# A change to a kernel

A Trainium2 kernel in raw Bass. Each change is traced through the code before it is run; then its result is given, and at the end why.

## The inputs

From the reference program:

~~~python
D_MODEL = 1024
BATCH = 1
SEQ = 512
DEPTH = 1
DEC_BATCH = 1
DEC_SEQ = 256
PAST_LEN = 128
A_HEADS = 4
A_HD = 64
A_VD = 2 * A_HD
A_ROT = A_HD // 4
A_THETA = 500000.0
Q_BLOCK = 128
R_HEADS = 4
R_DK = 64
R_DV = 2 * R_DK
R_CHUNK = 128
R_THETA = 10000.0
N_GROUPS = 4
EXPERTS_PER_GROUP = 8
N_EXPERTS = N_GROUPS * EXPERTS_PER_GROUP
TOP_K = 2
D_EXPERT = 512
EXPERT_BLOCK = 256
EPS = 1e-6
A_QK_W = A_HEADS * 2 * A_HD
A_V_W = A_HEADS * A_VD
R_QK_W = R_HEADS * R_DK
R_V_W = R_HEADS * R_DV
IN_WIDTHS = (A_QK_W, A_QK_W, A_V_W, R_QK_W, R_QK_W, R_V_W, R_V_W, D_MODEL, D_MODEL)
D_IN = sum(IN_WIDTHS)
kernel_name = 'hybrid_diffattn_retention_hmoe'
_drawn_inputs = setup_inputs
def setup_inputs(seed: int = 0) -> dict:
    key = jax.random.key(seed)
    ks = jax.random.split(key, 24)
    f32 = jnp.float32
    def nrm(k, shape, scale):
        return jax.random.normal(k, shape, f32) * scale
    base_decay = jnp.log(-jnp.log1p(-(2.0 ** (-5.0 - jnp.arange(R_HEADS, dtype=f32)))))
    return {
        'x_prompt': nrm(ks[0], (BATCH, SEQ, D_MODEL), 1.0),
        'x_sample': nrm(ks[1], (DEC_BATCH, DEC_SEQ, D_MODEL), 1.0),
        'attn_norm_g': 1.0 + nrm(ks[2], (DEPTH, D_MODEL), 0.02),
        'w_in': nrm(ks[3], (DEPTH, D_MODEL, D_IN), D_MODEL ** -0.5),
        'lam_q1': nrm(ks[4], (DEPTH, A_HD), 0.1),
        'lam_k1': nrm(ks[5], (DEPTH, A_HD), 0.1),
        'lam_q2': nrm(ks[6], (DEPTH, A_HD), 0.1),
        'lam_k2': nrm(ks[7], (DEPTH, A_HD), 0.1),
        'subln_g': 1.0 + nrm(ks[8], (DEPTH, A_VD), 0.02),
        'ret_decay_f': base_decay[None, :] + nrm(ks[9], (DEPTH, R_HEADS), 0.05),
        'ret_decay_b': base_decay[None, :] + nrm(ks[10], (DEPTH, R_HEADS), 0.05),
        'w_pa': nrm(ks[11], (DEPTH, A_V_W, D_MODEL), A_V_W ** -0.5),
        'w_pb': nrm(ks[12], (DEPTH, R_V_W, D_MODEL), R_V_W ** -0.5),
        'w_out': nrm(ks[13], (DEPTH, D_MODEL, D_MODEL), D_MODEL ** -0.5),
        'ffn_norm_g': 1.0 + nrm(ks[14], (DEPTH, D_MODEL), 0.02),
        'w_rg': nrm(ks[15], (DEPTH, D_MODEL, N_GROUPS), D_MODEL ** -0.5),
        'b_rg': nrm(ks[16], (DEPTH, N_GROUPS), 0.01),
        'w_re': nrm(ks[17], (DEPTH, N_GROUPS, D_MODEL, EXPERTS_PER_GROUP), D_MODEL ** -0.5),
        'b_re': nrm(ks[18], (DEPTH, N_GROUPS, EXPERTS_PER_GROUP), 0.01),
        'w1': nrm(ks[19], (DEPTH, N_EXPERTS, D_MODEL, D_EXPERT), D_MODEL ** -0.5),
        'w3': nrm(ks[20], (DEPTH, N_EXPERTS, D_MODEL, D_EXPERT), D_MODEL ** -0.5),
        'w2': nrm(ks[21], (DEPTH, N_EXPERTS, D_EXPERT, D_MODEL), D_EXPERT ** -0.5),
        'final_norm_g': 1.0 + nrm(ks[22], (D_MODEL,), 0.02),
    }
def setup_inputs(seed=0):
    import zlib
    import numpy as np
    out = dict(_drawn_inputs(seed))
    spreads = {}
    factors = {'subln_g': 2.948,
     'b_rg': 15.713,
     'b_re': 7.74,
     'final_norm_g': 22.544,
     'ffn_norm_g': 2.703}
    for name, (base, spread) in spreads.items():
        noise = np.random.default_rng([zlib.crc32(name.encode()), seed]).standard_normal(out[name].shape)
        drawn = base * np.exp(spread * noise) if base else spread * noise
        out[name] = jnp.asarray(drawn.astype(out[name].dtype))
    for name, factor in factors.items():
        out[name] = (out[name] * factor).astype(out[name].dtype)
    return out
~~~

## The kernel

This version passes the check below. Parts that the changes do not touch are left out, as marked.

~~~python
from contextlib import ExitStack
import concourse.bass as bass
from concourse import mybir
F32 = mybir.dt.float32
F32R = mybir.dt.float32r
I32 = mybir.dt.int32
U32 = mybir.dt.uint32
ALU = mybir.AluOpType
ACT = mybir.ActivationFunctionType
AX = mybir.AxisListType
P = 128
D = 1024
KC = D // P
SEQS = (512, 256)
T = sum(SEQS)
NT = T // P
H = 4
HD = 64
VD = 128
D_IN = 5120
NCH = D_IN // 512
C_Q, C_V, C_R, C_VR, C_GR, C_GA, C_GB = 0, 1024, 1536, 2048, 2560, 3072, 4096
# ... lines 23 to 33 stand in the diff
RELW = 7 * P
PIECE = 2048
RAWS = 6
HLS = 4
ZP = 2 * NCH
PP = 8
PRE = ZP + PP
P_HI = (3, 0, 1, 2)
P_LO = (0, 1, 2, 3)
# ... lines 43 to 50 stand in the diff
def constants():
    import numpy as np
    t = np.zeros((P, NCST), np.float32)
    def put(name, v):
        a, b = _c[name]
        t[:, a:b] = v
# ... lines 57 to 60 left out
    put("rel", np.arange(RELW)[None, :] - 3 * P - i[:, None])
    for rot, theta, cn, sn in ((16, 500000.0, "cosA", "sinA"), (64, 10000.0, "cosR", "sinR")):
        inv = np.float32(theta) ** (-np.arange(0, rot, 2, dtype=np.float32) / np.float32(rot))
        inv = inv.astype(np.float32)
        ang = (np.arange(512, dtype=np.float32)[:, None] * inv[None, :]).astype(np.float32)
        for f, n in ((np.cos, cn), (np.sin, sn)):
# ... lines 67 to 78 stand in the diff
    ctx = ExitStack()
    base = (nc.sbuf_base + 63) // 64 * 64
    RAW_O, HL_O, D_O, E_O = 0, 48 * KB, 112 * KB, 160 * KB
    def at(name, off, shape, dt=F32):
        return nc.alloc_sbuf_tensor_at(name, shape, dt, offset=base + off)
    raw = [at(f"raw{s}", RAW_O + s * 8 * KB, [P, PIECE]) for s in range(RAWS)]
    whi = [at(f"whi{s}", HL_O + s * 8 * KB, [P, PIECE], F32R) for s in range(HLS)]
    wlo = [at(f"wlo{s}", HL_O + (HLS + s) * 8 * KB, [P, PIECE], F32R) for s in range(HLS)]
# ... lines 87 to 93 left out
    CST_O = E_O
    cst = at("cst", CST_O, [P, NCST])
    W_O = CST_O + (NCST * 4 + 63) // 64 * 64
    off = [W_O]
    def small(name, shape, dt=F32):
        n = 4
        for s in shape[1:]:
            n *= s
        t = at(name, off[0], shape, dt)
        off[0] += (n + 31) // 32 * 32
        return t
# ... lines 105 to 114 left out
    rc = small("rc", [P, 2, 2])
    gates = small("gates", [P, 2, NT])
    slotf = small("slotf", [P, 2, NT])
    sloti = small("sloti", [P, 2, NT], U32)
    idxt = small("idxt", [P, NB + 1], I32)
# ... lines 120 to 126 stand in the diff
    sdum = small("sdum", [P, 1])
    F_O = off[0]
    FREE = 212800 - F_O
    assert FREE >= 36 * KB + 2400, FREE
    xin = at("xin", F_O, [P, NT, D])
# ... lines 132 to 134 left out
    zrow = at("zrow", F_O + 36 * KB, [P, 256])
# ... lines 136 to 168 left out
    t2 = at("t2", D_O + 5 * KB, [P, NT, NE])
    Ab = at("Ab", D_O + 6 * KB, [P, NT, NE])
    nov = at("nov", D_O + 7 * KB, [P, NE])
    run = at("run", D_O + 7 * KB + 128, [P, 2, NE // 2 + NE])
    first = at("first", D_O + 7 * KB + 512, [P, NE])
    last_row = at("last_row", D_O + 7 * KB + 640, [P, NE])
# ... lines 175 to 192 stand in the diff
    fj = [at(f"fj{s}", HL_O + (7 + s) * 4 * KB, [P, D]) for s in range(2)]
    ps = [ctx.enter_context(nc.psum_tensor(f"ps{i}", [P, 512], F32)) for i in range(8)]
    def C(name):
        a, b = _c[name]
        return cst[:, a:b]
# ... lines 198 to 203 stand in the diff
    with ctx:
        s_cst = sem("s_cst")
        s_par = sem("s_par")
        s_x = [sem(f"s_xt{t}") for t in range(NT)]
# ... lines 208 to 214 stand in the diff
        s_rstd1 = sem("s_rstd1")
        s_xs = sem("s_xs")
        s_nT = sem("s_nT")
# ... lines 218 to 265 left out
        s_w = sem("s_w")
        s_x2 = sem("s_x2")
        s_rp = sem("s_rp")
        s_sq2 = sem("s_sq2")
        s_rr = sem("s_rr")
        s_rst = [sem(f"s_rst{s}") for s in range(2)]
# ... lines 272 to 278 left out
        s_bc = sem("s_bc")
        s_br = sem("s_br")
        s_tb = sem("s_tb")
# ... lines 282 to 299 stand in the diff
        s_md = sem("s_md")
        s_zr = sem("s_zr")
        s_g1 = [sem(f"s_g1{t}") for t in range(NT)]
# ... lines 303 to 311 left out
        x_tiles = [A["x_prompt"][0, t * P:(t + 1) * P, :] for t in range(4)] + \
                  [A["x_sample"][0, t * P:(t + 1) * P, :] for t in range(2)]
        o_tiles = [A["y_prompt"][0, t * P:(t + 1) * P, :] for t in range(4)] + \
                  [A["y_sample"][0, t * P:(t + 1) * P, :] for t in range(2)]
# ... lines 316 to 332 stand in the diff
        SEQ_NT = (4, 2)
        ITS = [(s, h, qt) for s in range(2) for h in range(H) for qt in range(SEQ_NT[s])]
        def rotary(eng, link, v, half, cs, sn, tmp):
            groups = v.shape[1]
            x1, x2_ = v[:, :, 0:half], v[:, :, half:2 * half]
# ... lines 338 to 346 left out
        def _(sp):
            for t in range(2):
                sp.dma_start(xin[:, t, :], x_tiles[t]).then_inc(s_x[t], 16)
            sp.dma_start(cst[:, :], A["consts"]).then_inc(s_cst, 16)
            sp.dma_start(gn1[:, :], A["attn_norm_g"][0].rearrange("(p c) -> p c", c=KC)).then_inc(s_par, 16)
            sp.dma_start(gsub[:, :], A["subln_g"][0].rearrange("(p c) -> p c", c=1)).then_inc(s_par, 16)
            sp.dma_start(decay[:, 0:4], A["ret_decay_f"].partition_broadcast(P)[:, 0, :]).then_inc(s_par, 16)
            sp.dma_start(decay[:, 4:8], A["ret_decay_b"].partition_broadcast(P)[:, 0, :]).then_inc(s_par, 16)
            for k, n in enumerate(("lam_q1", "lam_k1", "lam_q2", "lam_k2")):
                sp.dma_start(lamr[:, k, :], A[n].partition_broadcast(P)[:, 0, :]).then_inc(s_par, 16)
            def z_piece(i, j):
                c = bass.ds(i * 1024 + (j // 2) * 512, 512)
                sp.dma_start(raw[j][:, :].rearrange("p (c n) -> p c n", n=512),
                             w_in[:, 4 * (j % 2):4 * (j % 2) + 4, c]).then_inc(s_raw[j], 16)
# ... lines 361 to 367 left out
            def z_pieces(i):
                for j in range(4):
                    sp.wait_ge(s_lo, 4 * i + (j - 3))
# ... lines 371 to 373 left out
            def z_rows(s, dst, c0, n, done):
                t0, nt = SEQ_T0[s], SEQ_NT[s]
                rows = z_d[t0 * P:(t0 + nt) * P, :].rearrange("(t p) n -> p t n", p=P)
                sp.dma_start(dst[s][:, :, :], rows[:, :, c0:c0 + n]).then_inc(done[s], 16)
# ... lines 378 to 382 left out
            sp.wait_ge(s_zmm, NCH * NT)
# ... lines 384 to 386 left out
            sp.wait_ge(s_lo, ZP)
# ... lines 388 to 392 left out
            def p_piece(p):
                slot = (3 + p) % RAWS
                dst = raw[slot][:, :].rearrange("p (c n) -> p c n", n=512)
                if p < 4:
                    src = w_pab[p % 2][:, :, (p // 2) * 512:(p // 2) * 512 + 512]
                else:
                    q = p - 4
                    src = w_out[:, 4 * (q % 2):4 * (q % 2) + 4, (q // 2) * 512:(q // 2) * 512 + 512]
                sp.dma_start(dst, src).then_inc(s_raw[slot], 16)
# ... lines 402 to 408 left out
            for k in range(4):
                sp.wait_ge(s_zst[k], 16 * NCH * NT // 4)
# ... lines 411 to 424 left out
            for k in range(3, 2 * NT):
                gate_half(k)
                if k in (4, 6):
                    p = 4 + k // 2
# ... lines 429 to 435 stand in the diff
                sp.dma_start(wrt[:, :, NG + g * EPG:NG + (g + 1) * EPG],
                             A["w_re"][0, g].rearrange("(p c) e -> p c e", c=KC)).then_inc(s_rp, 16)
            sp.dma_start(brt[:, 0:NG], A["b_rg"].partition_broadcast(P)[:, 0, :]).then_inc(s_rp, 16)
            sp.dma_start(brt[:, NG:NG + NE],
                         A["b_re"].rearrange("a g e -> a (g e)").partition_broadcast(P)[:, 0, :]).then_inc(s_rp, 16)
            for t in range(NT):
                if t == 0:
                    sp.wait_ge(s_mgd, 2 * NT)
# ... lines 444 to 459 stand in the diff
                if t < 3:
                    sp.wait_ge(s_yf, t + 1)
                else:
# ... lines 463 to 466 left out
        def _(pe):
            def split_mm(out, ah, al, bh, bl, first, last):
                pe.matmul(out, ah, bh, start=first, stop=False)
                pe.matmul(out, ah, bl, start=False, stop=False)
                return pe.matmul(out, al, bh, start=False, stop=last)
# ... lines 472 to 484 left out
            def z_chunk(i, m):
                for t in range(NT):
# ... lines 487 to 493 left out
                    for j in range(2):
                        s = 2 * m + j
                        if t == 0:
                            pe.wait_ge(s_lo, 4 * i + (s + 1))
# ... lines 498 to 502 left out
                        if t == NT - 1 and j == 0:
                            mm.then_inc(s_pe, 1)
# ... lines 505 to 512 left out
            def to_columns(s):
                for g in range(12):
# ... lines 515 to 519 left out
                    for t in range(SEQ_NT[s]):
                        src = zqk[s][:, t, g * P:(g + 1) * P] if g < 8 else zr[s][:, t, (g - 8) * P:(g - 7) * P]
# ... lines 522 to 541 left out
            def attend(s, i0):
                nt = SEQ_NT[s]
                S = nt * P
# ... lines 545 to 617 left out
            for n in range(4 * NT):
# ... lines 619 to 627 left out
                if t == 0:
                    pe.wait_ge(s_lo, ZP + m + 1)
# ... lines 630 to 662 left out
            for t in range(NT):
# ... lines 664 to 666 left out
                for n in range(2):
                    if t >= 1:
                        pe.wait_ge(s_x2, 2 * t + n - 1)
                    for j in range(2):
                        p = 2 * n + j
                        if t == 0:
                            pe.wait_ge(s_lo, ZP + 4 + p + 1)
# ... lines 674 to 679 left out
                        if t == NT - 1 and j == 0:
                            mm.then_inc(s_pe, 1)
                    mm.then_inc(s_w, 1)
# ... lines 683 to 690 left out
            pe.matmul(ps[3][:, 0:NT * NE], C("tri"), picked, start=True, stop=False, skip_group_check=True)
            for u in range(1, NT + 1):
                mm = pe.matmul(ps[3][:, u * NE:(NT + 1) * NE], C("ones"), picked[:, 0:(NT + 1 - u) * NE],
# ... lines 694 to 763 stand in the diff
                act.wait_ge(s_raw[slot_raw], 16 * use)
                if freed is not None:
                    act.wait_ge(*freed)
                act.activation(ehi[slot][:, :], raw[slot_raw][:, :], ACT.Copy).then_inc(s_hi, 1)
# ... lines 768 to 777 left out
            def input_hi(t):
                for n in (2 * t, 2 * t + 1):
                    act.wait_ge(s_ntc, n + 1)
                    act.activation(xTh[:, 4 * (n % 2):4 * (n % 2) + 4, t * P:(t + 1) * P],
                                   junk[:, (n % 2) * 512:(n % 2 + 1) * 512].rearrange("p (c k) -> p c k", k=P),
                                   ACT.Copy).then_inc(s_nth, 1)
# ... lines 784 to 804 left out
            def z_out(i, m, t):
# ... lines 806 to 810 left out
                act.activation(zst[k][:, :], ps[k][:, :], ACT.Copy).then_inc(s_zev, 1)
            def z_step(i, last=False):
                first = isinstance(i, int) and i == 0
# ... lines 814 to 830 left out
            def columns_out(s):
                S = SEQ_NT[s] * P
# ... lines 833 to 845 left out
            def attend(s, i0):
                nt = SEQ_NT[s]
                S = nt * P
                i1 = i0 + H * nt
                def exps(n):
# ... lines 851 to 853 left out
                    for c in range(2):
                        src = ps[2 * (n % 2) + c][:, 0:S] if s == 0 else ps[n % 2][:, c * S:(c + 1) * S]
# ... lines 856 to 868 left out
                for n in range(i0, i1):
                    if n + 1 < i1:
                        exps(n + 1)
                    if n == 2:
                        for q in range(2):
                            act.wait_ge(s_zlv[q], 16 * 3)
                            act.activation(silu[q][:, :, :], zgr[q][:, :, :], ACT.Sigmoid).then_inc(s_sg, 1)
# ... lines 876 to 882 left out
                    act.activation(attT[n % 2][:, 0:S], ps[4][:, 0:S], ACT.Copy).then_inc(s_aTc, 1)
# ... lines 884 to 910 left out
            def gate(k):
                act.wait_ge(s_gl[k % 2], 16 * (k // 2 + 1))
                act.activation(gat[k % 2][:, :, :], gat[k % 2][:, :, :], ACT.Sigmoid).then_inc(s_sgm, 1)
# ... lines 914 to 928 left out
            merge_hi(3)
            for k in range(4, 2 * NT):
                gate(k)
# ... lines 932 to 939 stand in the diff
                    act.wait_ge(s_mT, n + 1)
                    if t >= 2:
                        act.wait_ge(s_w, 2 * (t - 1))
                    act.activation(mTh[t % 2][:, 4 * j:4 * j + 4, :].rearrange("p c k -> p (c k)"),
                                   ps[4 + n % 2][:, :], ACT.Copy).then_inc(s_mTh, 1)
            def route_copy(t):
                for j in range(2):
# ... lines 947 to 949 left out
                    act.activation(rT[:, 4 * j:4 * j + 4, :].rearrange("p c k -> p (c k)"),
                                   ps[j][:, :], ACT.Copy).then_inc(s_rTc, 1)
# ... lines 952 to 954 left out
            for t in range(NT):
# ... lines 956 to 959 left out
                act.wait_ge(s_x2, 2 * t + 2)
                if t >= 2:
                    act.wait_ge(s_rst[t % 2], 16 * (t // 2))
# ... lines 963 to 1015 stand in the diff
                    act.wait_ge(s_sq3, t - 1)
                act.activation(fj[t % 2][:, :], x2[:, t, :], ACT.Square, accum_out=ssq[:, t:t + 1]).then_inc(s_sq3, 1)
                for u in {3: (0, 1), NT - 1: (2,)}.get(t, ()):
# ... lines 1019 to 1021 left out
        def _(dve):
            n_link = [0]
            def link(ins):
                n_link[0] += 1
                ins.then_inc(s_dv, 1)
                dve.wait_ge(s_dv, n_link[0])
            def lo_piece(slot_raw, slot, q, slot_hi=None):
                dve.wait_ge(s_hi, q)
                hi = ehi[slot if slot_hi is None else slot_hi]
                dve.tensor_tensor(elo[slot][:, :], raw[slot_raw][:, :], hi[:, :].bitcast(F32),
                                  ALU.subtract).then_inc(s_lo, 1)
# ... lines 1033 to 1046 left out
            dve.sem_inc(s_lame, 1)
# ... lines 1048 to 1051 left out
            dve.sem_inc(s_gsub, 1)
# ... lines 1053 to 1059 left out
            dve.sem_inc(s_rstd1, 1)
# ... lines 1061 to 1070 left out
            def input_columns(t):
                input_gain(2 * t)
                input_gain(2 * t + 1)
                for n in (2 * t, 2 * t + 1):
                    dve.wait_ge(s_nth, n + 1)
                    sl = (slice(None), slice(4 * (n % 2), 4 * (n % 2) + 4), slice(t * P, (t + 1) * P))
                    dve.tensor_tensor(xTl[sl], half_columns(n), xTh[sl].bitcast(F32), ALU.subtract).then_inc(s_ntl, 1)
# ... lines 1078 to 1108 left out
            def attend(s, i0):
                nt = SEQ_NT[s]
                S = nt * P
# ... lines 1112 to 1247 left out
            for t in range(NT):
# ... lines 1249 to 1251 left out
                for n in range(2):
                    dve.wait_ge(s_w, 2 * t + n + 1)
                    dve.tensor_tensor(x2[:, t, n * 512:(n + 1) * 512], ps[6 + n][:, :],
                                      xres[:, n * 512:(n + 1) * 512], ALU.add).then_inc(s_x2, 1)
# ... lines 1256 to 1287 left out
                    link(dve.tensor_tensor(t, t, C("erank").unsqueeze(1).to_broadcast([P, nt, NE]), ALU.mult))
# ... lines 1289 to 1299 left out
            dve.sem_inc(s_Ab, 1)
            link(dve.memset(run[:, :, :], 0.0))
            link(dve.tensor_tensor(v6[:, 2, :], v6[:, 6, :], v6[:, 5, :], ALU.subtract))
            dve.sem_inc(s_re, 1)
            dve.wait_ge(s_rk, 1)
            cnt = ps[3][:, NT * NE:(NT + 1) * NE]
# ... lines 1306 to 1311 left out
            a, d = 0, 1
            while d < NE:
                link(dve.tensor_tensor(run[:, 1 - a, Z0:], run[:, a, Z0:], run[:, a, Z0 - d:Z0 + NE - d], ALU.add))
# ... lines 1315 to 1321 stand in the diff
            for k, Ak in enumerate((A1, A2)):
                link(dve.tensor_tensor(t2[:, :, :], t1[:, :, :], Ak[:, :, :], ALU.mult))
# ... lines 1324 to 1330 stand in the diff
            link(dve.scalar_tensor_tensor(out=last_row[:, :], in0=here.to_broadcast([P, NE]), scalar=float(CAP),
                                          in1=first[:, :], op0=ALU.mult, op1=ALU.subtract))
# ... lines 1333 to 1359 stand in the diff
            link(dve.tensor_scalar(v6[:, 8, :], v6[:, 3, :], 1.0, None, ALU.add))
            link(dve.tensor_tensor(v6[:, 7, :], v6[:, 7, :], v6[:, 8, :], ALU.mult))
# ... lines 1362 to 1405 stand in the diff
                dve.sem_inc(s_rstd3, 1)
            for t in range(NT):
                dve.wait_ge(s_g1[t], 32)
                link(dve.scalar_tensor_tensor(out=x2[:, t, :], in0=ya[t][0][:, :], scalar=gates[:, 0, t:t + 1],
                                              in1=x2[:, t, :], op0=ALU.mult, op1=ALU.add))
                dve.scalar_tensor_tensor(out=x2[:, t, :], in0=ya[t][1][:, :], scalar=gates[:, 1, t:t + 1],
                                         in1=x2[:, t, :], op0=ALU.mult, op1=ALU.add).then_inc(s_c2, 1)
# ... lines 1413 to 1420 left out
        def _(pool):
# ... lines 1422 to 1429 left out
            def link(ins):
                n_link[0] += 1
                ins.then_inc(s_pl, 1)
                pool.wait_ge(s_pl, n_link[0])
# ... lines 1434 to 1443 left out
            for t in range(2):
                rotary(pool, link, zqk[1][:, t, :].rearrange("p (g d) -> p g d", d=HD), 8,
                       C("cosA")[:, t * 8:(t + 1) * 8], C("sinA")[:, t * 8:(t + 1) * 8], rt_p)
                rotary_r(1, t)
            pool.sem_inc(s_rotp, 1)
# ... lines 1449 to 1507 stand in the diff
                for k in range(2):
                    pool.indirect_dma_start(out=ya[t][k][:, :], out_offset=None, in_=y_d,
                                            in_offset=bass.IndirectOffsetOnAxis(ap=sloti[:, k, t:t + 1], axis=0)
# ... lines 1511 to 1535 left out
~~~

## The check

Each version is built for the chip and then run in the instruction-level simulator with its race detector on. The run must end, and the outputs must be finite and agree with the reference within bounds. A version can fail by a data race, a semaphore race, a deadlock, NaN or inf, wrong values, a read of memory that it has not written, or a refusal by the build. The simulator fills memory that was never written with NaN and refuses most reads of bytes that still belong to an earlier tile. The race detector takes semaphore waits and drains, with what follows from them, as order. Queue order serves between TensorE's matmuls and transposes, except in the row-tile case below; on another engine it does not order a compute instruction's write after an earlier compute instruction's read, whatever the distance. It also counts as data races, when nothing orders them, two engines on one PSUM bank and 32-partition quadrant, reads included; two matmuls from different row tiles of one tiling mode into one bank and quadrant; and two Pool instructions in which different Q7 cores both read or both write the same 16 partitions, the cores being counted from each operand's start partition. A wait on an engine's compute instruction covers its earlier compute instructions. Most reads of SBUF or PSUM bytes last written under another tensor's name are refused, padding included.

## Change 1, to the kernel above

~~~diff
--- before.py
+++ after.py
@@ -23,11 +23,11 @@
 NG, EPG = 4, 8
 NE = NG * EPG
 FF = 512
-CAP = 128
+CAP = 64
 MAXB = T // CAP
 NOV = (2 * T) // (CAP + 1)
 NB = NE + NOV
-QR = CAP // 4
+EW = 12288
 EPS = 1e-6
 LAM_INIT = 0.8 - 0.6
 KB = 1024
@@ -43,8 +43,8 @@
 _c = {}
 _n = 0
 for _name, _w in (("ident", P), ("tri", P), ("ones", P), ("rel", RELW), ("cosA", 32), ("sinA", 32),
-                  ("cosR", 128), ("sinR", 128), ("e128", NE), ("grank", NG), ("erank", NE),
-                  ("iota", P), ("thr", MAXB - 1), ("quart", 3), ("tok", NT)):
+                  ("cosR", 128), ("sinR", 128), ("ecap", NE), ("grank", NG), ("erank", NE),
+                  ("iota", P), ("half", 1), ("thr", MAXB - 1), ("tok", NT)):
     _c[_name] = (_n, _n + _w)
     _n += _w
 NCST = _n
@@ -67,12 +67,12 @@
             v = f(ang.astype(np.float64)).astype(np.float32).reshape(4, P, rot // 2)
             put(n, v.transpose(1, 0, 2).reshape(P, -1))
     e = np.arange(NE)
-    put("e128", e * CAP)
+    put("ecap", e * CAP)
     put("grank", NG - np.arange(NG))
     put("erank", EPG - e % EPG)
     put("iota", np.arange(P))
     put("thr", CAP * np.arange(1, MAXB))
-    put("quart", QR * np.arange(1, 4))
+    put("half", (i // CAP)[:, None])
     put("tok", i[:, None] + P * np.arange(NT)[None, :])
     return t
 def hybrid_layer(nc, A):
@@ -120,7 +120,6 @@
     gq = small("gq", [P, 4, NT, NG])
     v6 = small("v6", [P, 9, NT])
     nbi = small("nbi", [1, 1], I32)
-    quarters = small("quarters", [1, NB + 1], I32)
     served = small("served", [1, NB + 1], I32)
     bcol = small("bcol", [P, 8])
     idxb = small("idxb", [P, 1], I32)
@@ -175,18 +174,17 @@
     bt = at("bt", D_O + 8 * KB, [P, (MAXB - 1) * NE])
     sbf = at("sbf", D_O + 9 * KB + 640, [P, 2, 2, NT])
     Bt = at("Bt", D_O + 10 * KB, [P, 2 * NT, NB + 1])
-    Rt = at("Rt", D_O + 12 * KB + 512, [P, NT, P])
-    XT_O = D_O
-    eTh = at("eTh", XT_O, [P, KC, P], F32R)
-    eTl = at("eTl", XT_O + 4 * KB, [P, KC, P], F32R)
-    hTh = at("hTh", XT_O + 8 * KB, [P, 4, P], F32R)
-    hTl = at("hTl", XT_O + 10 * KB, [P, 4, P], F32R)
-    sg = at("sg", XT_O + 12 * KB, [P, 512])
-    hh = at("hh", XT_O + 14 * KB, [P, 512])
-    xg = at("xg", XT_O + 40 * KB, [P, D])
-    ystage = at("ystage", XT_O + 44 * KB, [P, D])
-    ehi = whi + [at(f"whi{s}", F_O + s % 4 * 8 * KB, [P, PIECE], F32R) for s in (4, 5)]
-    elo = wlo + [at(f"wlo{s}", F_O + (2 + s % 4) * 8 * KB, [P, PIECE], F32R) for s in (4, 5)]
+    Rt = at("Rt", D_O + 13 * KB, [P, NT, P])
+    ehi, elo = whi, wlo
+    rawe = at("rawe", RAW_O, [P, 2 * EW])
+    cur13 = [at("cur13a", HL_O + 48 * KB, [P, 2, PIECE]), at("cur13b", F_O, [P, 2, PIECE])]
+    cur2 = at("cur2", F_O + 16 * KB, [P, 2 * PIECE])
+    xT = at("xT", D_O, [P, 4, P])
+    hT = at("hT", D_O + 2 * KB, [P, 2, P])
+    sg = at("sg", D_O + 3 * KB, [P, 256])
+    hh = at("hh", D_O + 4 * KB, [P, 256])
+    xg = at("xg", D_O + 40 * KB, [P, 512])
+    ystage = at("ystage", D_O + 44 * KB, [P, 512])
     ya = [[at(f"ya{t}{k}", RAW_O + (2 * t + k) * 4 * KB, [P, D]) for k in range(2)] for t in range(NT)]
     gf = at("gf", HL_O, [P, D])
     yo = [at(f"yo{t}", HL_O + (1 + t) * 4 * KB, [P, D]) for t in range(NT)]
@@ -198,6 +196,7 @@
     ident = C("ident")
     z_d = nc.dram_tensor("z_scratch", [T, D_IN], F32, kind="Internal").ap()
     xn_d = nc.dram_tensor("xn_scratch", [T, D], F32, kind="Internal").ap()
+    xn_halves = xn_d.rearrange("t (h n) -> (t h) n", h=2)
     y_d = nc.dram_tensor("y_scratch", [NB * CAP, D], F32, kind="Internal").ap()
     def sem(name):
         return ctx.enter_context(nc.semaphore(name))
@@ -208,7 +207,6 @@
         s_raw = [sem(f"s_raw{s}") for s in range(RAWS)]
         s_hi = sem("s_hi")
         s_lo = sem("s_lo")
-        s_lo1 = sem("s_lo1")
         s_pe = sem("s_pe")
         s_sq = sem("s_sq")
         s_dv = sem("s_dv")
@@ -282,18 +280,25 @@
         s_tbm = sem("s_tbm")
         s_ic = sem("s_ic")
         s_nb = sem("s_nb")
-        s_h13 = sem("s_h13")
+        s_sgm = sem("s_sgm")
+        s_w1 = [sem(f"s_w1{s}") for s in range(2)]
+        s_w3 = [sem(f"s_w3{s}") for s in range(2)]
+        s_w2 = [sem(f"s_w2{s}") for s in range(2)]
+        s_c13 = sem("s_c13")
+        s_cw2 = sem("s_cw2")
+        s_ga = sem("s_ga")
+        s_gb = sem("s_gb")
+        s_gc = sem("s_gc")
         s_gx = sem("s_gx")
         s_idx = sem("s_idx")
-        s_eT = sem("s_eT")
-        s_eTh = sem("s_eTh")
-        s_eTl = sem("s_eTl")
-        s_h1 = sem("s_h1")
-        s_sgm = sem("s_sgm")
-        s_h = sem("s_h")
+        s_tx = sem("s_tx")
+        s_xt = sem("s_xt")
+        s_13 = sem("s_13")
+        s_sge = sem("s_sge")
+        s_hm = sem("s_hm")
+        s_hh = sem("s_hh")
         s_hT = sem("s_hT")
-        s_hTh = sem("s_hTh")
-        s_hTl = sem("s_hTl")
+        s_hTc = sem("s_hTc")
         s_y = sem("s_y")
         s_yc = sem("s_yc")
         s_ys = sem("s_ys")
@@ -316,17 +321,8 @@
         w_in = A["w_in"][0].rearrange("(p c) n -> p c n", c=KC)
         w_out = A["w_out"][0].rearrange("(p c) n -> p c n", c=KC)
         w_pab = [A[n][0].rearrange("(h p) n -> p h n", p=P) for n in ("w_pa", "w_pb")]
-        e_w = {"w1": A["w1"][0].rearrange("e (p c) f -> e p (c f)", c=KC),
-               "w3": A["w3"][0].rearrange("e (p c) f -> e p (c f)", c=KC),
-               "w2": A["w2"][0].rearrange("e (p c) n -> e p (c n)", c=4)}
-        ZEROS = [(q, e, e + 8) for q in range(1, 4) for e in range(0, NE, 8)] + [(q, NE, NB) for q in range(4)]
-        NZ = len(ZEROS)
+        e_w = [A[n][0].rearrange("e (h p c) f -> e p h (c f)", h=2, p=P) for n in ("w1", "w3", "w2")]
         O_BANK = ((2, 3, 2, 3), (5, 7, 4, 6))
-        def rest_done(eng, e, j):
-            if j == 1:
-                eng.wait_ge(s_lo1, e + 1)
-            else:
-                eng.wait_ge(s_lo, 5 * e + (PRE + j + (j == 0)))
         def expert_of(eng, b):
             return eng.value_load(served[0:1, bass.ds(b, 1)], min_val=0, max_val=NE)
         SEQ_T0 = (0, 4)
@@ -429,7 +425,6 @@
                     sp.wait_ge(s_lo, ZP + p - 5)
                     p_piece(p)
             sp.wait_ge(s_mgd, 2 * NT)
-            sp.wait_ge(s_ys, 16 * NZ)
             sp.dma_start(g2[:, :], A["ffn_norm_g"].partition_broadcast(P)[:, 0, :]).then_inc(s_rp, 16)
             sp.dma_start(wrt[:, :, 0:NG], A["w_rg"][0].rearrange("(p c) g -> p c g", c=KC)).then_inc(s_rp, 16)
             for g in range(NG):
@@ -444,16 +439,25 @@
                 else:
                     sp.wait_ge(s_x2, 2 * t)
                 sp.dma_start(xres[:, :], x_tiles[t]).then_inc(s_xr, 16)
-            def e_pieces(e):
-                for j in range(6):
-                    if not isinstance(e, int):
-                        rest_done(sp, e - 1, j)
-                    src = e_w[("w1", "w3", "w2")[j // 2]][bass.ds(e, 1), :, (j % 2) * PIECE:(j % 2 + 1) * PIECE]
-                    sp.dma_start(raw[j][:, :], src[0]).then_inc(s_raw[j], 16)
+            def weight(e, par, k, done):
+                c = par * EW + k * 2 * PIECE
+                sp.dma_start(rawe[:, c:c + 2 * PIECE].rearrange("p (h n) -> p h n", h=2),
+                             e_w[k][bass.ds(e, 1)][0]).then_inc(done[par], 16)
+            def expert(e, par):
+                if not isinstance(e, int):
+                    sp.wait_ge(s_c13, 2 * e - 2)
+                weight(e, par, 0, s_w1)
+                weight(e, par, 1, s_w3)
+                if not isinstance(e, int):
+                    sp.wait_ge(s_cw2, e - 1)
+                weight(e, par, 2, s_w2)
             sp.wait_ge(s_lo, PRE)
-            e_pieces(0)
-            with sp.Fori(1, NE) as e:
-                e_pieces(e)
+            expert(0, 0)
+            sp.wait_ge(s_w, 2 * NT)
+            expert(1, 1)
+            with sp.Fori(1, NE // 2) as i:
+                expert(2 * i, 0)
+                expert(2 * i + 1, 1)
             sp.wait_ge(s_md, 1)
             sp.dma_start(gf[:, :], A["final_norm_g"].rearrange("(a n) -> a n", a=1).partition_broadcast(P)[:, 0, :]).then_inc(s_gf, 16)
             for t in (0, 1, 3, 4, 2, 5):
@@ -694,70 +698,54 @@
                                start=False, stop=(u == NT), skip_group_check=True)
             mm.then_inc(s_rk, 1)
             pe.wait_ge(s_bc, 1)
-            for k in range(2):
-                mm = pe.matmul(ps[5][0:1, k * P:(k + 1) * P], bcol[:, k:k + 1], ident,
-                               start=True, stop=True, skip_group_check=True)
-            mm.then_inc(s_br, 1)
+            pe.matmul(ps[5][0:1, 0:P], bcol[:, 0:1], ident, start=True, stop=True).then_inc(s_br, 1)
             for q in range(2 * NT):
                 pe.wait_ge(s_tb, q + 1)
                 pe.matmul(ps[4][:, 0:NB + 1], Rt[:, q % NT, :], Bt[:, q, :],
                           start=(q == 0), stop=(q == 2 * NT - 1)).then_inc(s_tbm, 1)
             pe.wait_ge(s_nb, 1)
             nb = pe.value_load(nbi[0:1, 0:1], min_val=NE, max_val=NB)
-            def x_to_columns(b, j):
+            def rows_to_columns(b):
                 pe.wait_ge(s_gx, 16 * b + 16)
                 for c in range(4):
-                    mm = pe.transpose(ps[2 + j][:, c * P:(c + 1) * P], xg[:, 4 * j + c::KC], ident)
-                mm.then_inc(s_eT, 1)
-            def e_block(b, last):
-                e = expert_of(pe, b)
-                pe.wait_ge(s_eTl, 2 * b + 2)
-                for m in range(2):
-                    for j in range(2):
-                        q = 2 * m + j
-                        rest_done(pe, e, q)
-                        for k in range(4):
-                            c = 4 * j + k
-                            mm = split_mm(ps[m][:, :], eTh[:, c, :], eTl[:, c, :],
-                                          ehi[q][:, k * 512:(k + 1) * 512], elo[q][:, k * 512:(k + 1) * 512],
-                                          c == 0, c == KC - 1)
-                        if j == 0:
-                            mm.then_inc(s_pe, 1)
-                    mm.then_inc(s_h1, 1)
-                if not last:
-                    x_to_columns(b + 1, 0)
-                pe.wait_ge(s_h, b + 2)
-                for c in range(4):
-                    mm = pe.transpose(ps[4][:, c * P:(c + 1) * P], hh[:, c::4], ident)
+                    mm = pe.transpose(ps[2][:, c * P:(c + 1) * P], xg[:, c::4], ident)
+                mm.then_inc(s_tx, 1)
+            def up(b):
+                pe.wait_ge(s_xt, b + 1)
+                for h in range(2):
+                    pe.wait_ge((s_ga, s_gb)[h], b + 1)
+                    for c in range(4):
+                        for u in range(2):
+                            mm = pe.matmul(ps[0][u * CAP:(u + 1) * CAP, :], xT[:, c, h * CAP:(h + 1) * CAP],
+                                           cur13[h][:, :, c * 512 + u * 256:c * 512 + u * 256 + 256],
+                                           start=(h == 0 and c == 0), stop=(h == 1 and c == 3))
+                mm.then_inc(s_13, 1)
+            def hidden_to_columns(b):
+                pe.wait_ge(s_hh, b + 2)
+                for k in range(2):
+                    mm = pe.transpose(ps[1][:, k * P:(k + 1) * P], hh[:, k::2], ident)
                 mm.then_inc(s_hT, 1)
-                if not last:
-                    x_to_columns(b + 1, 1)
-                pe.wait_ge(s_hTh, b + 1)
-                pe.wait_ge(s_yc, 2 * b + 2)
-                for j in range(2):
-                    q = 4 + j
-                    rest_done(pe, e, q)
-                    parts = [(k, n, slice(k * D + n * 512, k * D + n * 512 + 512)) for k in range(2) for n in range(2)]
-                    for k, n, w in parts:
-                        c = 2 * j + k
-                        pe.matmul(ps[6 + n][:, :], hTh[:, c, :], ehi[q][:, w], start=(c == 0), stop=False)
-                        pe.matmul(ps[6 + n][:, :], hTh[:, c, :], elo[q][:, w], start=False, stop=False)
-                    if j == 0:
-                        pe.wait_ge(s_hTl, b + 1)
-                    for k, n, w in parts:
-                        c = 2 * j + k
-                        mm = pe.matmul(ps[6 + n][:, :], hTl[:, c, :], ehi[q][:, w], start=False, stop=(c == 3))
-                    if j == 0:
-                        mm.then_inc(s_pe, 1)
+            def down(b):
+                pe.wait_ge(s_hTc, b + 1)
+                pe.wait_ge(s_gc, b + 1)
+                pe.wait_ge(s_yc, b + 1)
+                for h in range(2):
+                    for k in range(2):
+                        for u in range(2):
+                            c = h * PIECE + k * D + u * 512
+                            mm = pe.matmul(ps[6][u * CAP:(u + 1) * CAP, :], hT[:, k, h * CAP:(h + 1) * CAP],
+                                           cur2[:, c:c + 512], start=(h == 0 and k == 0), stop=(h == 1 and k == 1))
                 mm.then_inc(s_y, 1)
-            x_to_columns(0, 0)
-            x_to_columns(0, 1)
-            pe.sem_inc(s_h1, 2)
-            pe.sem_inc(s_hT, 1)
-            pe.sem_inc(s_y, 1)
-            with pe.Fori(0, nb - 1) as b:
-                e_block(b, last=False)
-            e_block(nb - 1, last=True)
+            rows_to_columns(0)
+            up(0)
+            rows_to_columns(1)
+            hidden_to_columns(0)
+            with pe.Fori(1, nb) as b:
+                up(b)
+                rows_to_columns(b + 1)
+                down(b - 1)
+                hidden_to_columns(b)
+            down(nb - 1)
         @block.scalar
         def _(act):
             def hi_piece(slot_raw, use, slot, freed=None):
@@ -932,8 +920,6 @@
                 if k == NT + 1:
                     merge_hi(4)
                     merge_hi(5)
-            def e_hi0(j):
-                hi_piece(j, (7, 7, 7, 8, 3, 2)[j], j)
             def merged_hi(t):
                 for j in range(2):
                     n = 2 * t + j
@@ -963,53 +949,54 @@
                     act.wait_ge(s_rTm, 2 * (t - 1))
                 act.activation(rrow[t % 2][:, :], x2[:, t, :], ACT.Square, accum_out=ssq[:, t:t + 1]).then_inc(s_sq2, 1)
             route_copy(NT - 1)
-            for j in range(6):
-                e_hi0(j)
+            act.wait_ge(s_w, 2 * NT)
+            act.wait_ge(s_w1[0], 16)
+            act.wait_ge(s_w3[0], 16)
+            for h in range(2):
+                act.activation(cur13[h][:, :, :], rawe[:, 0:4 * PIECE].rearrange("p (k n) -> p k n", k=2)
+                               [:, :, h * PIECE:(h + 1) * PIECE], ACT.Copy).then_inc(s_c13, 1)
+            act.wait_ge(s_w2[0], 16)
+            act.wait_ge(s_rst[0], 16 * NT // 2)
+            act.activation(cur2[:, :], rawe[:, 4 * PIECE:6 * PIECE], ACT.Copy).then_inc(s_cw2, 1)
+            act.wait_ge(s_c13, 2)
+            act.sem_inc(s_ga, 1)
+            act.sem_inc(s_gb, 1)
+            act.wait_ge(s_cw2, 1)
+            act.sem_inc(s_gc, 1)
             act.wait_ge(s_re, 1)
             act.activation(gq[:, 1, :, :], gq[:, 0, :, :], ACT.Exp).then_inc(s_re, 1)
             act.activation(v6[:, 3, :], v6[:, 2, :], ACT.Exp).then_inc(s_re, 1)
             act.wait_ge(s_nb, 1)
             nb = act.value_load(nbi[0:1, 0:1], min_val=NE, max_val=NB)
-            def x_hi(n, j):
-                act.wait_ge(s_eT, n * 2 + (j + 1))
-                act.activation(eTh[:, 4 * j:4 * j + 4, :].rearrange("p c k -> p (c k)"), ps[2 + j][:, :],
-                               ACT.Copy).then_inc(s_eTh, 1)
-            def e_hi(b, e, j):
-                freed = ((s_pe, 3 * b + NCH), (s_h1, 2 * b + 1), (s_pe, 3 * b + (NCH + 1)),
-                         (s_h1, 2 * b + 2), (s_pe, 3 * b + (NCH + 2)), (s_y, b + 1))[j]
-                hi_piece(j, e + (7, 7, 7, 8, 3, 2)[j], j, freed)
-            def e_block(b, last):
+            def gate_half_of_hidden(b):
+                act.wait_ge(s_13, b + 1)
+                act.wait_ge(s_hh, b + 1)
+                act.activation(sg[:, :], ps[0][:, 0:256], ACT.Sigmoid).then_inc(s_sge, 1)
+            def hidden_out(b):
+                act.wait_ge(s_hT, b + 2)
+                act.activation(hT[:, :, :].rearrange("p k n -> p (k n)"), ps[1][:, 0:256], ACT.Copy).then_inc(s_hTc, 1)
+            def rows_out(b):
+                act.wait_ge(s_y, b + 1)
+                act.wait_ge(s_ys, 32 * b + 32)
+                act.activation(ystage[:, :], ps[6][:, :], ACT.Copy).then_inc(s_yc, 1)
+            act.sem_inc(s_yc, 1)
+            act.activation(sdum[:, :], cst[:, 0:1], ACT.Sigmoid)
+            gate_half_of_hidden(0)
+            hidden_out(0)
+            with act.Fori(1, nb) as b:
                 act.activation(sdum[:, :], cst[:, 0:1], ACT.Sigmoid)
-                if not last:
-                    e, e1 = expert_of(act, b), expert_of(act, b + 1)
-                def next_pieces(js):
-                    if not last:
-                        with act.If(e1 > e):
-                            for j in js:
-                                e_hi(b + 1, e1, j)
-                next_pieces((0,))
-                act.wait_ge(s_h1, 2 * b + 3)
-                act.wait_ge(s_h, b + 1)
-                act.activation(sg[:, :], ps[0][:, :], ACT.Sigmoid).then_inc(s_sgm, 1)
-                next_pieces((1,))
-                act.wait_ge(s_hT, b + 2)
-                act.wait_ge(s_y, b + 1)
-                act.activation(hTh[:, :, :].rearrange("p c k -> p (c k)"), ps[4][:, :], ACT.Copy).then_inc(s_hTh, 1)
-                if not last:
-                    x_hi(b + 1, 0)
-                    x_hi(b + 1, 1)
-                next_pieces((2, 3, 4))
-                act.wait_ge(s_y, b + 2)
-                act.wait_ge(s_ys, 16 * b + 16 * NZ)
-                for n in range(2):
-                    act.activation(ystage[:, n * 512:(n + 1) * 512], ps[6 + n][:, :], ACT.Copy).then_inc(s_yc, 1)
-                next_pieces((5,))
-            x_hi(0, 0)
-            x_hi(0, 1)
-            act.sem_inc(s_yc, 2)
-            with act.Fori(0, nb - 1) as b:
-                e_block(b, last=False)
-            e_block(nb - 1, last=True)
+                e0, e = expert_of(act, b - 1), expert_of(act, b)
+                gate_half_of_hidden(b)
+                rows_out(b - 1)
+                hidden_out(b)
+                with act.If(e > e0):
+                    act.wait_ge(s_w2[0], 16 * (e // 2) + 16)
+                    act.wait_ge(s_w2[1], 16 * ((e + 1) // 2))
+                    act.activation(cur2[:, :], rawe[:, bass.ds((e % 2) * EW + 4 * PIECE, 2 * PIECE)],
+                                   ACT.Copy).then_inc(s_cw2, 1)
+                act.wait_ge(s_cw2, e + 1)
+                act.sem_inc(s_gc, 1)
+            rows_out(nb - 1)
             for t in range(NT):
                 act.wait_ge(s_c2, t + 1)
                 if t >= 2:
@@ -1315,7 +1302,7 @@
                 a, d = 1 - a, 2 * d
             incl = run[:, a, Z0:]
             link(dve.tensor_tensor(first[:, :], incl, nov[:, :], ALU.subtract))
-            link(dve.scalar_tensor_tensor(out=first[:, :], in0=first[:, :], scalar=float(CAP), in1=C("e128"),
+            link(dve.scalar_tensor_tensor(out=first[:, :], in0=first[:, :], scalar=float(CAP), in1=C("ecap"),
                                           op0=ALU.mult, op1=ALU.add))
             rank = ps[3][:, 0:NT * NE].rearrange("p (t e) -> p t e", e=NE)
             link(dve.tensor_tensor(t1[:, :, :], rank, first[:, :].unsqueeze(1).to_broadcast([P, NT, NE]), ALU.add))
@@ -1324,7 +1311,7 @@
                 link(dve.tensor_reduce(slotf[:, k, :], t2[:, :, :], AX.X, ALU.add))
             link(dve.tensor_copy(sloti[:, :, :], slotf[:, :, :]))
             bp = bt[:, 0:4 * NT].bitcast(U32).rearrange("p (a k t) -> p a k t", a=2, k=2)
-            dve.tensor_scalar(bp[:, 0, :, :], sloti[:, :, :], 7, None, ALU.logical_shift_right)
+            dve.tensor_scalar(bp[:, 0, :, :], sloti[:, :, :], 6, None, ALU.logical_shift_right)
             link(dve.tensor_scalar(bp[:, 1, :, :], sloti[:, :, :], CAP - 1, None, ALU.bitwise_and))
             link(dve.tensor_copy(sbf[:, :, :, :], bp))
             here = C("tok")[:, 0:1]
@@ -1333,27 +1320,20 @@
             link(dve.tensor_scalar(t2[:, 0, :], last_row[:, :], 0.0, None, ALU.is_ge))
             link(dve.tensor_reduce(bcol[:, 2:3], t2[:, 0, :], AX.X, ALU.add))
             link(dve.tensor_scalar(bcol[:, 0:1], bcol[:, 2:3], -1.0, None, ALU.add))
-            link(dve.tensor_tensor(last_row[:, :], cnt, last_row[:, :], ALU.subtract))
-            link(dve.scalar_tensor_tensor(out=t2[:, 1, :], in0=C("e128"), scalar=1.0 / CAP, in1=bcol[:, 0:1].to_broadcast([P, NE]),
-                                          op0=ALU.mult, op1=ALU.is_equal))
-            link(dve.tensor_tensor(t2[:, 1, :], t2[:, 1, :], last_row[:, :], ALU.mult))
-            link(dve.tensor_reduce(bcol[:, 3:4], t2[:, 1, :], AX.X, ALU.add))
-            link(dve.tensor_tensor(bcol[:, 4:7], bcol[:, 3:4].to_broadcast([P, 3]), C("quart"), ALU.is_gt))
-            link(dve.tensor_reduce(bcol[:, 1:2], bcol[:, 4:7], AX.X, ALU.add))
             dve.sem_inc(s_bc, 1)
             for q in range(2 * NT):
                 k, t = q // NT, q % NT
                 if q >= NT:
                     dve.wait_ge(s_tbm, q - NT + 1)
-                dve.tensor_scalar(Rt[:, t, :], C("iota"), sbf[:, 1, k, t:t + 1], None, ALU.is_equal)
+                dve.tensor_scalar(Rt[:, t, :].rearrange("p (h n) -> p h n", h=2),
+                                  C("iota")[:, 0:CAP].unsqueeze(1).to_broadcast([P, 2, CAP]), sbf[:, 1, k, t:t + 1], None, ALU.is_equal)
                 dve.tensor_scalar(Bt[:, q, :], C("iota")[:, 0:NB + 1], sbf[:, 0, k, t:t + 1],
                                   C("tok")[:, t:t + 1], ALU.is_equal, ALU.mult).then_inc(s_tb, 1)
             link(dve.tensor_scalar(nbi[:, 0:1], run[0:1, a, Z0 + NE - 1:Z0 + NE], float(NE), None, ALU.add))
             dve.wait_ge(s_br, 1)
-            dve.tensor_copy(served[:, :], ps[5][0:1, 0:NB + 1])
-            link(dve.tensor_copy(quarters[:, :], ps[5][0:1, P:P + NB + 1]))
+            link(dve.tensor_copy(served[:, :], ps[5][0:1, 0:NB + 1]))
             dve.wait_ge(s_tbm, 2 * NT)
-            link(dve.tensor_copy(idxt[:, :], ps[4][:, 0:NB + 1]))
+            link(dve.tensor_scalar(idxt[:, :], ps[4][:, 0:NB + 1], 2.0, C("half"), ALU.mult, ALU.add))
             dve.sem_inc(s_nb, 1)
             dve.wait_ge(s_re, 3)
             link(dve.tensor_reduce(v6[:, 7, :], gq[:, 1, :, :], AX.X, ALU.add))
@@ -1362,44 +1342,38 @@
             link(dve.reciprocal(gates[:, 0, :], v6[:, 7, :]))
             link(dve.tensor_tensor(gates[:, 1, :], gates[:, 0, :], v6[:, 3, :], ALU.mult))
             nb = dve.value_load(nbi[0:1, 0:1], min_val=NE, max_val=NB)
-            def x_lo(n, j):
-                dve.wait_ge(s_eTh, n * 2 + (j + 1))
-                dve.tensor_tensor(eTl[:, 4 * j:4 * j + 4, :].rearrange("p c k -> p (c k)"), ps[2 + j][:, :],
-                                  eTh[:, 4 * j:4 * j + 4, :].rearrange("p c k -> p (c k)").bitcast(F32),
-                                  ALU.subtract).then_inc(s_eTl, 1)
-            def e_lo(e, j):
-                lo_piece(j, j, 6 * e + (PRE + j + 1))
-            def e_block(b, last):
-                if not last:
-                    e, e1 = expert_of(dve, b), expert_of(dve, b + 1)
-                    with dve.If(e1 > e):
-                        e_lo(e1, 0)
-                dve.wait_ge(s_sgm, b + (2 * NT + 1))
+            def columns_of_rows(b):
+                dve.wait_ge(s_tx, b + 1)
+                if not isinstance(b, int):
+                    dve.wait_ge(s_13, b)
+                dve.tensor_copy(xT[:, :, :].rearrange("p c k -> p (c k)"), ps[2][:, :]).then_inc(s_xt, 1)
+            def hidden(b):
+                dve.wait_ge(s_sge, b + 1)
                 dve.wait_ge(s_hT, b + 1)
-                dve.tensor_tensor(hh[:, :], ps[0][:, :], sg[:, :], ALU.mult).then_inc(s_h13, 1)
-                dve.wait_ge(s_h13, b + 1)
-                dve.wait_ge(s_h1, 2 * b + 4)
-                dve.tensor_tensor(hh[:, :], ps[1][:, :], hh[:, :], ALU.mult).then_inc(s_h, 1)
-                dve.wait_ge(s_hTh, b + 1)
-                dve.tensor_tensor(hTl[:, :, :].rearrange("p c k -> p (c k)"), ps[4][:, :],
-                                  hTh[:, :, :].rearrange("p c k -> p (c k)").bitcast(F32),
-                                  ALU.subtract).then_inc(s_hTl, 1)
-                if not last:
-                    x_lo(b + 1, 0)
-                    x_lo(b + 1, 1)
-                    with dve.If(e1 > e):
-                        for j in (2, 3, 4, 5):
-                            e_lo(e1, j)
-            dve.wait_ge(s_lo, PRE + 3)
-            dve.wait_ge(s_rst[0], 16 * NT // 2)
-            for j in range(4, 6):
-                e_lo(0, j)
-            x_lo(0, 0)
-            x_lo(0, 1)
-            dve.sem_inc(s_h, 1)
+                dve.tensor_tensor(hh[:, :], ps[0][:, 0:256], sg[:, :], ALU.mult).then_inc(s_hm, 1)
+                dve.wait_ge(s_hm, b + 1)
+                dve.tensor_tensor(hh[:, :], ps[0][:, 256:512], hh[:, :], ALU.mult).then_inc(s_hh, 1)
+            def next_up(b):
+                e, e1 = expert_of(dve, b), expert_of(dve, b + 1)
+                columns_of_rows(b + 1)
+                hidden(b)
+                with dve.If(e1 > e):
+                    for k in (s_w1, s_w3):
+                        dve.wait_ge(k[0], 16 * (e1 // 2) + 16)
+                        dve.wait_ge(k[1], 16 * ((e1 + 1) // 2))
+                    pair = rawe[:, bass.ds((e1 % 2) * EW, 4 * PIECE)].rearrange("p (k n) -> p k n", k=2)
+                    for h in range(2):
+                        dve.tensor_copy(cur13[h][:, :, :], pair[:, :, h * PIECE:(h + 1) * PIECE]).then_inc(s_c13, 1)
+                dve.wait_ge(s_c13, 2 * e1 + 1)
+                dve.sem_inc(s_ga, 1)
+                dve.wait_ge(s_c13, 2 * e1 + 2)
+                dve.sem_inc(s_gb, 1)
+            dve.sem_inc(s_hh, 1)
+            dve.sem_inc(s_hT, 1)
+            columns_of_rows(0)
             with dve.Fori(0, nb - 1) as b:
-                e_block(b, last=False)
-            e_block(nb - 1, last=True)
+                next_up(b)
+            hidden(nb - 1)
             def last_norm(a, b):
                 dve.wait_ge(s_sq3, b)
                 rsqrt(a, b, D, link)
@@ -1449,59 +1423,41 @@
             silu_steps(1)
             pool.memset(zrow[:, :], 0.0).then_inc(s_zr, 1)
             pool.wait_ge(s_zr, 1)
-            by_quarter = y_d.rearrange("(e q r) n -> q e (r n)", q=4, r=QR)
-            for q, e0, e1 in ZEROS:
-                pool.dma_start(by_quarter[q, e0:e1].rearrange("e (p c) -> p e c", c=256),
-                               zrow[:, :].unsqueeze(1).to_broadcast([P, e1 - e0, 256])).then_inc(s_ys, 16)
+            rest = y_d[NE * CAP:NB * CAP, :].rearrange("(e r) (q c) -> (r q) e c", r=32, c=256)
+            for u in range(2):
+                pool.dma_start(rest[:, u * NOV:(u + 1) * NOV, :],
+                               zrow[:, :].unsqueeze(1).to_broadcast([P, NOV, 256])).then_inc(s_ys, 16)
             pool.wait_ge(s_hi, ZP + 1)
             pool.tensor_tensor(elo[P_LO[0]][:, :], raw[3][:, :], ehi[P_HI[0]][:, :].bitcast(F32),
                                ALU.subtract).then_inc(s_lo, 1)
             for t in range(NT):
                 pool.wait_ge(s_rr, t + 1)
                 pool.dma_start(xn_d[t * P:(t + 1) * P, :], rrow[t % 2][:, :]).then_inc(s_rst[t % 2], 16)
-            for j in range(4):
-                pool.wait_ge(s_hi, PRE + j + 1)
-                pool.tensor_tensor(elo[j][:, :], raw[j][:, :], ehi[j][:, :].bitcast(F32),
-                                   ALU.subtract).then_inc(s_lo1 if j == 1 else s_lo, 1)
             for k in range(2):
                 pool.wait_ge(s_rst[k], 16 * NT // 2)
             pool.wait_ge(s_nb, 1)
             nb = pool.value_load(nbi[0:1, 0:1], min_val=NE, max_val=NB)
-            def rows_in(n):
-                pool.indirect_dma_start(out=xg[0:n, :], out_offset=None, in_=xn_d,
-                                        in_offset=bass.IndirectOffsetOnAxis(ap=idxb[0:n, 0:1], axis=0)).then_inc(s_gx, 16)
             def gather(b):
                 pool.tensor_copy(idxb[:, :], idxt[:, bass.ds(b, 1)]).then_inc(s_ic, 1)
                 pool.wait_ge(s_ic, b + 1)
                 pool.sem_inc(s_idx, 1)
-                if isinstance(b, int) and b == 0:
-                    rows_in(CAP)
-                else:
-                    q = pool.value_load(quarters[0:1, bass.ds(b, 1)], min_val=0, max_val=3)
-                    for k in range(4):
-                        with pool.If(q == k):
-                            rows_in((k + 1) * QR)
+                pool.indirect_dma_start(out=xg[:, :], out_offset=None, in_=xn_halves,
+                                        in_offset=bass.IndirectOffsetOnAxis(ap=idxb[:, 0:1], axis=0)).then_inc(s_gx, 16)
             def store(b):
-                pool.wait_ge(s_yc, 2 * b + 4)
-                q = pool.value_load(quarters[0:1, bass.ds(b, 1)], min_val=0, max_val=3)
-                for k in range(4):
-                    n = (k + 1) * QR
-                    with pool.If(q == k):
-                        pool.dma_start(y_d[bass.ds(b * CAP, n), :], ystage[0:n, :]).then_inc(s_ys, 16)
+                pool.wait_ge(s_yc, b + 2)
+                for u in range(2):
+                    pool.dma_start(y_d[bass.ds(b * CAP, CAP), u * 512:(u + 1) * 512],
+                                   ystage[u * CAP:(u + 1) * CAP, :]).then_inc(s_ys, 16)
             gather(0)
-            pool.wait_ge(s_eT, 2)
+            pool.wait_ge(s_tx, 1)
             gather(1)
             with pool.Fori(0, nb - 1) as b:
-                e, e1 = expert_of(pool, b), expert_of(pool, b + 1)
-                with pool.If(e1 > e):
-                    pool.wait_ge(s_hi, 6 * e1 + (PRE + 2))
-                    pool.tensor_tensor(elo[1][:, :], raw[1][:, :], ehi[1][:, :].bitcast(F32),
-                                       ALU.subtract).then_inc(s_lo1, 1)
-                pool.wait_ge(s_eT, 2 * b + 4)
+                pool.wait_ge(s_tx, b + 2)
+                pool.wait_ge(s_gx, 16 * b + 32)
                 gather(b + 2)
                 store(b)
             store(nb - 1)
-            pool.wait_ge(s_ys, 16 * nb + 16 * NZ)
+            pool.wait_ge(s_ys, 32 * nb + 32)
             pool.wait_ge(s_gx, 16 * nb + 16)
             pool.sem_inc(s_md, 1)
             for t in range(NT):
~~~

### Trace

1. Hunks in order.
 - Sizes: CAP becomes 64, so MAXB = 12, NOV = 1536//65 = 23, NB = 55. EW = 12288.
 - Constants: `ecap`, `half`, wider `thr`.
 - Smalls: `quarters` goes.
 - Buffers: `Rt` moves to D_O+13 KB; new `rawe`, `cur13`, `cur2`, `xT`, `hT`, smaller `sg`, `hh`, `xg`, `ystage`.
 - DRAM: `xn_halves`.
 - Semaphores: split-phase ones go; `s_w1/3/2`, `s_c13`, `s_cw2`, `s_ga/gb/gc`, `s_tx`, `s_xt`, `s_13`, `s_sge`, `s_hm`, `s_hh`, `s_hTc` come.
 - SP: `s_ys` wait removed; double-buffered expert loads.
 - PE: plain fp32 `up`/`down` on banks 0, 6; transposes on 2, 1.
 - ACT: first copies, sigmoid, output and w2 copies.
 - DVE: 64-row block indices; w1/w3 copies.
 - Pool: two zero DMAs, half-row gather, two stores per block.

2. Space. `rawe` is 2*12288*4 = 98304 B, RAW_O 0 to 96 KB. `cur13a` is 16 KB at 96 to 112 KB, ending at D_O. `cur13b` takes F_O to +16 KB and `cur2` to +32 KB, below zrow at +36 KB. `bt` is 11*32*4 = 1408 B from 8192, ending 9600, before `sbf` at 9856, which ends 9952. `Bt` is 12*56*4 = 2688 B from 10240, ending 12928; `Rt` starts 13312 and ends 16384. It ended at 15872 before; what starts beyond is not printed. `idxt` and `served` grow by tens of bytes while `quarters` frees 192, so F_O does not rise.

3. Do the indices match? Slot>>6 is the block and slot&63 the row. `Rt` repeats the row match in both 64-column halves, so ps[4][i, b] is the token for i and i+64. `idxt` = 2*token + i//64 addresses a 512-wide half row. Thus xg partitions 0..63 hold the first half of D and 64..127 the second. Bounds: the deepest gather is column nb ≤ 55 and idxt has 56 columns. Unused slots give token 0, which is written.

4. Arithmetic of `up`. Transposing `xg[:, c::4]` puts D index h*512+4p+c at partition p; `e (h p c) f` with c=4 gives the same. Output partitions u*64.. hold hidden columns u*256.., w1 in 0:256 and w3 in 256:512. `hh[:, k::2]` gives hidden index u*256+2p+k; w2 with c=2 splits alike, and `h*PIECE + k*D + u*512` finds it. `down` leaves output half u at partitions 64u, and each store writes columns u*512.. from there. Values agree.

5. Written-bits. In bank 0, u=0 writes quadrants 0,1 and u=1 writes 2,3. Each group's first matmul (h=0, c=0) has start, and the Trainium skill's PSUM page limits its clearing to the quadrants written. The interleaved groups do not disturb each other. All 128 rows are used, so there is one row tile. Bank 6 is the same.

6. First weights. SP waits `s_lo, PRE`, so raw is consumed before rawe 0..48 KB is filled. `expert(1, 1)` overwrites whi and two wlo slots after `s_w, 2*NT`, when w_out matmuls are done. ACT waits s_w, then s_w1[0] and s_w3[0] at 16, and copies; cur2 waits `s_rst[0]` 48. Other tenants of F_O+16..32 KB, `xin` apart, are not printed; ACT now writes there instead of DVE, after route_copy(5).

7. Reload counts. Expert 2 waits s_c13 ≥ 2 and s_cw2 ≥ 1, exactly expert 0's copies. Expert 31 waits 60 and 30. DVE for e1=1 waits k[0] ≥ 16, k[1] ≥ 16; e1=2 needs 32 and 16; e1=31 needs 256 and 256. Every expert owns at least one block, so e1-e is 0 or 1 and no copy is skipped. Can two in-flight loads share one count? No: each parity's next load follows a copy that waited for the last.

8. Is cur13 overwritten under PE? DVE's `columns_of_rows(b + 1)` waits s_13 ≥ b+1, so up(b) has finished. cur2: ACT's rows_out(b-1) waits s_y ≥ b, so down(b-1) has finished.

9. `dve.sem_inc(s_ga, 1)` is a sequencer increment and could precede completion of the hh multiply that reads ps[0]. Would up(b+1) then collide? PE's preceding hidden_to_columns(b) waits s_hh ≥ b+2, attached to that multiply. For the weights themselves, s_c13 ≥ 2*e1+1 and +2 come from the copies. Both uses are ordered.

10. Other reuses.
 - xT: s_13.
 - ps[2]: rows_to_columns(b+1) follows up(b)'s s_xt ≥ b+1.
 - sg: s_hh ≥ b+1.
 - hh: s_hT ≥ b+1.
 - ps[1]: down(b-1) waited s_hTc ≥ b.
 - ps[6]: s_yc ≥ b+1.
 - hT: rewritten after s_hT ≥ b+2, whose transpose follows down(b-1) in PE order.

 The initial increment of s_hT precedes any PE increment of it, since PE needs DVE's hidden(0); PE does not increment s_hh or s_yc.

11. Trips. b=0: PE rows 0, up 0, rows 1, transpose hidden 0. DVE: xT 0, xT 1 after s_tx 2 and s_13 1, hidden 0. Middle b=5: up needs s_xt 6, s_ga 6 and s_gb 6, all from DVE trip 4; rows 6 needs s_gx 112, the seventh gather, pool trip 4, issued before store(4). Down 4 needs s_gc 5 from ACT trip 4. Last b=nb-1: rows(nb) needs 16*nb+16; gathers 0..nb give it. Hidden(nb-1) follows DVE's loop. No cycle.

12. Pool. idxb is rewritten after s_gx 16b+32, xg after s_tx b+2. Store(b) waits s_yc b+2. rows_out(0) waits s_ys 32, so the zero DMAs land before any store. They cover 1472 rows as 46 groups of 32, 23 per DMA, partitions (r q) = 128. Final wait 32*nb+32 matches.

13. Removed wait: SP no longer waits s_ys before loading g2, wrt, brt. If one overlapped zrow at F_O+36 KB, the load would race with the zero DMAs, as s_mgd says nothing of their completion. Those addresses are left out, so this stays open and is not counted as found.

14. Operands. Gather and stores touch SBUF and DRAM only. `tensor_scalar` on idxt has one PSUM input and a [P,1] pointer. Moving operand [P,2,256] has 512 elements, one bank. F32 weights avoid any rounding requirement. Tail: ya overwrites rawe after the last stores, which follow all copies through PE.

15. Weighing: the printed lines form a closed protocol. The riskiest new access is the DVE overwrite of cur13, closed by `dve.wait_ge(s_13, b)`. The remaining doubt is a data race from the removed s_ys wait or the unseen tenants under cur2. The forecast is a pass.

Verdict before the run: it passes the check (chance of passing: 66 in 100).

### Result

The version failed with a data race.

~~~text
RaceCondition: Single-core race (core 0)
WRITE(wrt_147) without proper synchronization with prior op READ(zrow_105) that updates s_ys to 32, but this WRITE only waited on s_ys >= 0. Both are SDMA packets (numbered per (queue, engine) ring, over the whole run, in the order their producers registered them): prior is packets on SWDGE queue 0 (qPoolDynamic) engines 0,1,2,3,4,5,6,7,8,9,10,11,12,13,14,15 (#61 on engine 0); current is packets on HWDGE queue of SP (qSPDynamicHW) engines 0,1,2,3,4,5,6,7,8,9,10,11,12,13,14,15 (#66 on engine 0): different DMA queues, and nothing but a waited semaphore orders packets across queues. Remedy: wait  [cut]
Prior Instruction I-5393 :  PL DMACopy out=[dt.float32@y_scratch_set+2850816:[[256, 128], [32768, 23], [1, 256]]] in=[dt.float32@zrow_105_set:[[256, 128], [0, 23], [1, 256]]] queue=qPoolDynamic mode=Copy oob_is_err=True cce_op=AluOpType.bypass single_packet=False ant_dge_precooked=False  update:S[s_ys]+=16
Current Instruction I-324 :  SP DMACopy out=[dt.float32@wrt_147_set:[[288, 128], [36, 8], [1, 4]]] in=[dt.float32@in_w_rg_set:[[4, 1024], [1, 1], [1, 4]]] queue=qSPDynamicHW mode=Copy oob_is_err=True cce_op=AluOpType.bypass single_packet=False ant_dge_precooked=False  update:S[s_rp]+=16
~~~

## Trying a fix

The message sets SP's load of wrt_147 (I-324) against the Pool queue's zero DMA I-5393. That DMA reads zrow_105 and brings s_ys to 32; the load's wait on s_ys is 0. The text is cut at its remedy. Pool issues two such DMAs, each adding 16, and no engine instruction reports that they have read zrow. Change 1 deleted `sp.wait_ge(s_ys, 16 * NZ)`, so only `sp.wait_ge(s_mgd, 2 * NT)` stands before the loads of g2, wrt and brt. That count does not cover the zero DMAs. Step 13 of the trace raised this doubt but left it open. A repair can restore the wait with the new total, 2 * 16 = 32. Placed before g2, it covers every router load, whichever of them share zrow's bytes.

~~~diff
--- before.py
+++ after.py
@@ -426,4 +426,5 @@
                     p_piece(p)
             sp.wait_ge(s_mgd, 2 * NT)
+            sp.wait_ge(s_ys, 32)
             sp.dma_start(g2[:, :], A["ffn_norm_g"].partition_broadcast(P)[:, 0, :]).then_inc(s_rp, 16)
             sp.dma_start(wrt[:, :, 0:NG], A["w_rg"][0].rearrange("(p c) g -> p c g", c=KC)).then_inc(s_rp, 16)
~~~

Only the full 32 lets SP load wrt, so both reads of zrow are over. Pool issues the zero DMAs without needing the router loads, so no cycle arises. Later stores follow rows_out(0), which itself waited for 32, so their increments come after the counted ones. The remaining risk is a race that this one hid, mainly ACT's earlier write of cur2 over left-out tenants of F_O + 16 KB to F_O + 32 KB. A pass is likelier than not. Chance of passing: 77 in 100.

The patched version passed the check.

The run confirms that the patched version passes; it was not run on a chip. The patch cures the fault: SP reaches the router loads with both zero DMAs complete. It gives up only an overlap that the change had opened, of those DMAs with SP's loads. Nothing of the new block scheme is undone. The message shows an overlap for `wrt` alone, so whether `g2` or `brt` needs the wait is not shown.

## Why change 1 failed

The Trainium skill's DMA page gives the rule: DMAs on different queues are ordered only by a completion semaphore that has been waited for at its full count. Before the change, `sp.wait_ge(s_ys, 16 * NZ)` did this for the bytes that the router loads take over.

On a chip the overlap could occur, but by the code it would likely harm no output (not run). The read cannot damage `wrt`. Stray values could land only in `y_d` rows from block 32 up; blocks below `nb` are then fully stored, after `s_ys` 32, and `sloti` points only at served blocks.

The trace in hindsight. Step 13 was on the exact place, then left the matter open and did not count it. Step 15 called the printed lines "a closed protocol" and ranked the `cur13` overwrite as riskiest, a place that raised no race in the patched version.

Step 13 named the overlap with `zrow` as a condition but did not use the deleted wait itself as evidence for it. In the kernel before the change, the increments of `s_ys` that could come before the routing loads were the `NZ` = 16 zero DMAs (12 + 4), and 16 * NZ = 256 was the total of exactly those. A wait for that total directly before loads into other buffers has one evident purpose: `zrow` must be finished with before its bytes are reused. The change kept `zrow`, kept zero DMAs that read it, kept the loads, and put no other `s_ys` wait on SP ahead of them.

Step 12's order, zero DMAs before stores, is right but concerns `y_d`, not the source `zrow`.

To carry over. When a change deletes a semaphore wait but keeps the DMAs that increment it, ask which buffers those DMAs read or write, and whether the instructions behind the old wait may overwrite bytes that they read or touch bytes that they write. If so, count the deletion as a probable race unless another wait covers their completion.
